# A change to a kernel

A Trainium2 kernel in raw Bass. Each change is traced through the code before it is run; then its result is given, and at the end why.

## The inputs

From the reference program:

~~~python
D_MODEL = 1024
BATCH = 1
SEQ = 256
DEPTH = 2
D_FF = 2816
FFN_RESID = 0.5
EPS = 1e-6
GM_WIDTH = 512
GM_GROUPS = 4
GM_GROUP_DIM = GM_WIDTH // GM_GROUPS
GM_CHUNK = 128
MLA_HEADS = 8
MLA_Q_RANK = 384
MLA_KV_RANK = 256
MLA_NOPE = 64
MLA_ROPE = 32
MLA_QK_DIM = MLA_NOPE + MLA_ROPE
MLA_V = 64
MLA_WIDTH = MLA_HEADS * MLA_V
ROPE_THETA = 10000.0
Q_BLOCK = 128
SSD_HEADS = 8
SSD_HEAD_DIM = 64
SSD_INNER = SSD_HEADS * SSD_HEAD_DIM
SSD_GROUPS = 2
SSD_STATE = 128
SSD_CONV = 4
SSD_CHUNK = 128
SSD_CONV_DIM = SSD_INNER + 2 * SSD_GROUPS * SSD_STATE
N_BRANCH = 3
BRANCH_WIDTH = 512
IN_WIDTHS = (2 * GM_WIDTH, MLA_Q_RANK, MLA_KV_RANK, MLA_ROPE, SSD_INNER, SSD_CONV_DIM, SSD_HEADS, N_BRANCH * D_MODEL)
IN_COLS = sum(IN_WIDTHS)
IN_OFFSETS = tuple(int(v) for v in np.cumsum(IN_WIDTHS)[:-1])
GRID_W = 64
CTX_LEN = 256
N_MIXERS = 4
MIX_RET, MIX_NAT, MIX_POOL, MIX_SWA = 0, 1, 2, 3
N_RET = len(range(MIX_RET, DEPTH, N_MIXERS))
NEG_INF = -1e30
ROPE_BASE = 10000.0
def setup_inputs(seed=0):
    out = dict(first_inputs(seed))
    for name, value in second_inputs(seed + 1).items():
        if name != "x":
            out[name + "_2"] = value
    return out
def setup_inputs(seed=0):
    import zlib
    import numpy as np
    out = dict(_drawn_inputs(seed))
    spreads = {}
    factors = {'gm_v_norm': 7.884,
     'mla_q_norm': 8.0,
     'mla_kv_norm': 6.185,
     'mla_q_gain': 8.0,
     'mla_k_gain': 8.0,
     'ssd_conv_b': 3.112,
     'b_mod_2': 6.347,
     'norm_g_2': 8.0,
     'ret_gn_g_2': 8.0,
     'nat_rpb_2': 64.0,
     'final_norm_g_2': 8.63}
    for name, (base, spread) in spreads.items():
        noise = np.random.default_rng([zlib.crc32(name.encode()), seed]).standard_normal(out[name].shape)
        drawn = base * np.exp(spread * noise) if base else spread * noise
        out[name] = jnp.asarray(drawn.astype(out[name].dtype))
    for name, factor in factors.items():
        out[name] = (out[name] * factor).astype(out[name].dtype)
    return out
~~~

## The kernel

This version passes the check below. Parts that the changes do not touch are left out, as marked.

~~~python
from contextlib import ExitStack
import concourse.bass as bass
from concourse import mybir
F32 = mybir.dt.float32
F32R = mybir.dt.float32r
I32 = mybir.dt.int32
ALU = mybir.AluOpType
ACT = mybir.ActivationFunctionType
AX = mybir.AxisListType.X
P = 128
D = 1024
KD = D // P
SEQ = 256
DEPTH = 2
# ... lines 15 to 29 left out
NRAW = 3
# ... lines 31 to 37 left out
NEXT_PART = {5: ((("nw", 0), 0), 0), 7: ((("nw", 0), 0), 1), 9: ((("nw", 1), 0), 0), 11: ((("nw", 1), 0), 1)}
KEEP_BUSY = {("mx", 0): (0, 8, 0), ("mx", 1): (0, 8, 0), ("f2", 0): (0, 10, 0), ("f2", 1): (0, 10, 0), ("f1", 1): (0, 8, 0),
             ("g1", 0): (0, 0, 10), ("r",): (0, 6, 10), ("g2", 0): (0, 0, 10), ("g1", 1): (0, 6, 10), ("n",): (0, 6, 10),
# ... lines 41 to 48 stand in the diff
    if name in (("f1", 0), ("last",)) or t != last_tile(name):
        return (("dve", 0, 512), ("act", 512, 512))
    return (("dve", 0, 256), ("dve", 256, 256), ("dve", 512, 256), ("act", 768, 256))
def scaled_part(name, t, k):
    return [c <= k * P < c + n for _, c, n in scaled_by(name, t)].index(True)
# ... lines 54 to 65 left out
C_IDENT, C_U, C_CAUSAL, C_ONES, C_NAT, C_FREQ, C_FLIP, C_END = (
    0, 128, 256, 384, 512, 576, 592, 720)
R_COS, R_SIN, R_DIST, R_END = 0, 256, 512, 1024
TWO_PI = 6.283185307179586
TP1, TP2 = 6.28125, 0.0019350051879882812
# ... lines 71 to 77 stand in the diff
            "lows_kept": "glow ulow", "probs": "pr npr", "probs_kept": "npT", "attended_hi": "yna", "scan": "cv dte expE expc st wexp", "squares": "ssa xn qkq"},
    "dve": {"parameters": "cols_copied angles lgx lg ctx_ready modc", "columns_hi": "xhv", "columns_lo": "xT yT ral rvl", "attended_lo": "yn",
# ... lines 80 to 86 stand in the diff
        for kind, stages in kinds.items() for stage in stages.split()}
class Ledger:
# ... lines 89 to 93 left out
    def sem(self, name):
        if name not in self.sems:
            self.sems[name] = self.ctx.enter_context(self.nc.semaphore(name))
        return self.sems[name]
# ... lines 98 to 111 left out
    def inc(self, stage, *key, also=(), frees=None):
        name = f"{self.name}_{KIND.get((self.name, stage), stage)}"
        n = self.l.count[name] = self.l.count.get(name, 0) + 1
        for event in ((stage, *key), *also):
            self.l.events[event] = (name, n)
        if frees is not None:
            self.l.freed[frees] = (name, n)
        return self.l.sem(name), 1
    def at(self, *event):
        return self.l.value(event)
# ... lines 122 to 124 left out
    def add(self, key, src, kt, n, by_columns=False):
# ... lines 126 to 135 left out
class Modulation:
    def __init__(self, slabs, w):
        self.halves, self.loads, self.steps, self.sums, self.rows, self.turns, self.columns = [], {}, {}, {}, {}, {}, {}
        for name, parts in MOD_PARTS.items():
            first, base = slabs.index[name, "gate", 0], len(self.halves)
            point = [mod_point(name, len(parts), i) for i in range(KD * len(parts))]
            for i, at in enumerate(point):
# ... lines 143 to 151 left out
                if k == KD - 1:
                    late = (1, 2, 3, 4) if name[0][0] == "g" else (2, 3, 5, 6)
# ... lines 154 to 157 left out
    def rows(m, k0, kt, c0, n):
        return m[k0 * P:(k0 + kt) * P, c0:c0 + n].rearrange("(k p) n -> p k n", p=P)
# ... lines 160 to 168 left out
        for half in range(2):
# ... lines 170 to 173 left out
        for half in range(2):
            s.add((("cq", l), half), rows(m, 4 * half, 4, CQ, 384), 4, 384)
        for half in range(2):
# ... lines 177 to 203 left out
        for half in range(2):
# ... lines 205 to 225 left out
    for half in range(2):
# ... lines 227 to 230 left out
def build(nc, w, consts, out, known):
    slabs = plan(w)
    mods = Modulation(slabs, w)
    with ExitStack() as ctx:
        L = Ledger(nc, ctx, known)
# ... lines 236 to 248 left out
        cst = place("cst", [P, C_FLIP])
        X = place("X", [P, 4, D])
        cols = place("cols", [P, 4, P])
        modc = place("modc", [P, DEPTH, 72, 2])
        scc = place("scc", [P, KD, 2])
        small = place("small", [P, 256])
        cs16 = place("cs16", [P, 2, 2, 16])
        aff = place("aff", [P, KD, 2])
# ... lines 257 to 263 left out
        KB = 1024
# ... lines 265 to 269 left out
        def arena(name, shape, off, dt=F32):
            t = nc.alloc_sbuf_tensor_at(name, list(shape), dt, offset=A0 + off)
            return t
        xn = arena("xn", [P, 4, D], 0)
        junk_v = arena("junk_v", [P, 512], -4 * KB)
        junk_a = arena("junk_a", [P, 512], -2 * KB)
        rowt = arena("rowt", [P, 4, P], 24 * KB)
        hh = arena("hh", [P, KF * 512], 0, F32R)
        hl = arena("hl", [P, KF * 512], 44 * KB, F32R)
        sg = arena("sg", [P, 2, 512], 88 * KB)
        us = arena("us", [P, 2, 512], 66 * KB)
        glow, ulow = arena("glow", [P, 512], 70 * KB), arena("ulow", [P, 512], 22 * KB)
        mraw = [arena(f"mraw{i}", [P, 2, D], (28 + 8 * i) * KB) for i in range(2)]
        macc = [arena(f"macc{i}", [P, 2, D], (72 + 8 * i) * KB) for i in range(2)]
# ... lines 284 to 289 stand in the diff
        xr = barena("xr", [P, 8, 259], 0)
        cv = barena("cv", [P, 8, 256], 9 * KB)
        xs = barena("xs", [P, 2, 512], 17 * KB)
# ... lines 293 to 301 left out
        cq = barena("cq", [P, 2, 384], 45 * KB)
        ckv = barena("ckv", [P, 2, 296], 48 * KB)
        wT = barena("wT", [P, 4, P], 51 * KB)
        ws = barena("ws", [P, 4, P], 53 * KB)
        merged = barena("merged", [P, 2, D], 55 * KB)
# ... lines 307 to 312 stand in the diff
        ckTh = barena("ckTh", [P, 2, 256], 23 * KB, F32R)
        ckTl = barena("ckTl", [P, 2, 256], 25 * KB, F32R)
        qk = barena("qk", [P, 2, 16, QK], 91 * KB)
# ... lines 316 to 334 left out
        Y = arena("Y", [P, 4, D], 54 * KB)
# ... lines 336 to 344 left out
        nt = arena("nt", [P, 512], 72 * KB)
# ... lines 346 to 350 left out
        ident = cst[:, C_IDENT:C_IDENT + P]
        upper = cst[:, C_U:C_U + P]
        ones = cst[:, C_ONES:C_ONES + P]
# ... lines 354 to 358 left out
        def unit(*key):
            return bank[L.known.bank_of[key]] if L.known else bank[0]
# ... lines 361 to 392 left out
        def stripe(t, n, l):
            return t[:, l, n * 512:(n + 1) * 512]
        def mirrored(a):
            return a.rearrange("p (a c) -> p a c", c=64)[:, :, ::-1]
        def view(tile, key):
            _, _, kt, n, _ = slabs.items[slabs.index[key]]
            return tile[:, 0:kt * n].rearrange("p (k n) -> p k n", n=n)
        def part_views(key, part):
            i = slabs.part_index[key, part]
            _, _, k0, kt, c0, n = slabs.parts[i]
# ... lines 403 to 415 left out
        def _(sp):
            e = Signals(L, "sp")
            def slab_range(a, b):
                for s in range(a, b):
                    key, src, _, _, _ = slabs.items[s]
                    if s >= NRAW:
                        old, _, _, _, parts = slabs.items[s - NRAW]
                        sp.wait_ge(*e.at("hi", old, parts - 1))
                        sp.wait_ge(*e.at("lo", old, parts - 1))
                    c0 = 0
                    for piece in pieces_of(src):
                        n = piece.shape[2]
                        sp.dma_start(view(raw[s % NRAW], key)[:, :, c0:c0 + n], piece).then_inc(landed[s % NRAW], 16)
                        c0 += n
                    for q in mods.loads.get(s, ()):
                        name, n, part = mods.halves[q]
                        if q >= 2:
                            sp.wait_ge(*e.at("mod_read", q - 2))
# ... lines 434 to 444 stand in the diff
            sp.dma_start(cst[:, P:C_FLIP], consts["cst"][:, P:C_FLIP]).then_inc(L.sem("cst_landed"), 16)
            slab_range(NRAW, slabs.index[("g", 0, 1, 1), 0])
            sp.dma_start(X[:, 2:4, :], w["ctx_2"][0].rearrange("(t p) n -> p t n", p=P)).then_inc(L.sem("ctx_landed"), 16)
            slab_range(slabs.index[("g", 0, 1, 1), 0], len(slabs.items))
            for t in range(2):
                for i, c in enumerate(OUT):
                    sp.wait_ge(*e.at("out_row", t, i))
                    sp.dma_start(out[0, t * P:(t + 1) * P, c], fo[:, t, c]).then_inc(L.sem("out_written"), 16)
            sp.wait_ge(L.sem("out_written"), 64)
# ... lines 454 to 456 left out
        def _(pe):
            e = Signals(L, "pe")
            def new(*key, ring="all"):
                u = RINGS[ring][L.units[ring] % len(RINGS[ring])]
                L.units[ring] += 1
                L.bank_of[key] = u
                if u in L.held:
                    pe.wait_ge(*L.reader_of(L.held[u]))
                L.held[u] = key
                return bank[u]
# ... lines 467 to 495 left out
            def feature_major_arriving(key, T, units, xh, xl, norm, ring):
                w = {0: split_ready(key, 0)}
                held = [new(*u, ring=ring) for u in units]
                for k in range(KD):
# ... lines 500 to 510 left out
                    for mc in range(2):
# ... lines 512 to 514 left out
                        if k == KD - 1:
                            also = [("used", key, mc)]
# ... lines 517 to 593 left out
            def rows_by_tile(keys, name, ps, xh, xl, k0, total, ring="all", ahead_of_tile=lambda t: None):
                tiles = sorted(ps)
                for t in tiles:
# ... lines 597 to 600 left out
                    for key in keys:
                        for part in range(slabs.items[slabs.index[key]][4]):
# ... lines 603 to 611 left out
                            if k == total:
                                m.then_inc(*e.inc(*name, t, also=used))
                            elif used:
                                m.then_inc(*e.inc("used", key, part))
            def token_major(keys, name, tiles, xh, xl, by_tile=0, ring="all", norm=None, ahead_of_tile=lambda t: None):
                ps = dict.fromkeys(tiles)
                total = sum(slabs.items[slabs.index[k]][2] for k in keys)
                k0 = 0
                for key in keys[:len(keys) - by_tile]:
# ... lines 621 to 627 stand in the diff
                else:
                    groups = (order[:-1], order[-1:]) if name in BEHIND_DOWN else (order,)
# ... lines 630 to 663 left out
            def ffn(name, T):
# ... lines 665 to 668 left out
                for g in range(GROUPS):
                    for half, part in enumerate(("gate", "up")):
                        if g == 9 and half == 1 and name in GATES_OF:
                            gate_row(GATES_OF[name])
                        first = name if g + half == 0 else None
                        if T == 256:
                            feature_pairs((name, part, g), (part, name, g), first)
                        else:
# ... lines 677 to 682 stand in the diff
                ring = "downs" if T == 256 else "all"
                for n in range(2):
# ... lines 685 to 691 left out
            def turn_parameters():
                pe.wait_ge(L.sem("cst_landed"), 16)
                pe.wait_ge(L.sem("params_landed"), L.all_params())
                pe.wait_ge(L.sem("norms_landed"), 16 * (GAIN_LOADS - 1))
                ps = new("cols", ring="params")
                for i in (1, 2, 3, 0):
# ... lines 698 to 709 stand in the diff
                    token_major([((name, l), 0), ((name, l), 1)], units, range(2), *xT[256], norm=norm, ring=ring)
                def gate_banks(br, n):
                    return {t: new("gp", l, br, n, t, ring="long" if br else "all") for t in range(2)}
# ... lines 713 to 778 left out
                        m.then_inc(*e.inc("op", l, h))
                turn_in(nm, 256)
# ... lines 781 to 786 stand in the diff
                    if i == 1:
                        turn_y(("cq", l), cq, 3, 256, ("cqn", l))
                        turn_y(("ck", l), ckv, 2, 256, ("ckn", l))
                project("z", ("zp", l))
                pe.wait_ge(*e.at("yT", ("cq", l), 2))
# ... lines 792 to 795 left out
                for k in range(2):
                    wh, wl = split_ready(("kv", l), k)
                    for n, t in ps:
                        m = mm3(ps[n, t][:, :], ckTh[:, k, t * P:(t + 1) * P], ckTl[:, k, t * P:(t + 1) * P],
                                wh[:, 0, n * 512:(n + 1) * 512], wl[:, 0, n * 512:(n + 1) * 512], k == 0, k == 1)
                        if k == 1:
                            also = [("used", ("kv", l), 1)] if n + t == 2 else []
# ... lines 803 to 1032 left out
        def first_slab(until, name):
            if name in FIRST:
                until(slabs.part_index[FIRST[name], 1])
# ... lines 1036 to 1049 left out
        def _(act):
            e = Signals(L, "act")
            split = [0]
            def until(s):
                while split[0] <= min(s, len(slabs.parts) - 1):
# ... lines 1055 to 1059 left out
                    src, hi, _ = part_views(key, part)
# ... lines 1061 to 1066 left out
            def squares(name, t, n):
                if n and squared_last(name, t):
                    return
                act.wait_ge(*e.at("X", name, t, n))
                if squared:
                    act.wait_ge(*e.at(*squared[-1]))
                squared.append(("ssa", name, t, n))
                A(junk_a[:, :], stripe(X, n, t), ACT.Square, scale=D ** -0.5,
                  accum_out=small[:, 4 * n + t:4 * n + t + 1]).then_inc(*e.inc("ssa", name, t, n))
# ... lines 1076 to 1079 left out
            def norm(name, T):
                def scaled(t):
                    act.wait_ge(*e.at("rstd", name, t))
                    if name == ("last",):
                        act.wait_ge(*e.at("by_gain", t))
                        A(fo[:, t, OUT[1]], fo[:, t, OUT[1]], ACT.Copy, scale=small[:, 8 + t:9 + t])\
                            .then_inc(*e.inc("out_row", t, 1))
                        return
                    for i, (engine, c, n) in enumerate(scaled_by(name, t)):
                        if engine == "act":
                            A(xn[:, t, c:c + n], X[:, t, c:c + n], ACT.Copy, scale=small[:, 8 + t:9 + t])\
                                .then_inc(*e.inc("xn", name, t, i))
                order, scales = tile_order(name, T), []
                if name == ("g2", 0):
# ... lines 1094 to 1098 left out
                    squares(name, 3, 1)
                    scaled(2)
# ... lines 1101 to 1110 stand in the diff
                        act.wait_ge(*e.at("used", (("f2", 1), "down", 1, 3), 1))
                    if scales and name in BEHIND_DOWN:
# ... lines 1113 to 1120 left out
            def turned(name, T, gain, bias):
                xTh = xT[T][0]
                act.wait_ge(*e.at("aff", name))
                if not bias:
                    for k in range(KD):
# ... lines 1126 to 1131 stand in the diff
                    for who in range(T // 256):
                        m = A(xn[:, 2 * who:2 * who + 2, k * P:(k + 1) * P],
                              unit("turn", name, k)[:, 256 * who:256 * who + 256].rearrange("p (t c) -> p t c", c=P),
                              ACT.Identity, scale=gain(k, who), bias=bias(k, who))
                    m.then_inc(*e.inc("xv", name, k, frees=("turn", name, k)))
            def turned_y(name, chunks, T, dst, gain=None):
                per = 512 // T
                for u in range((chunks + per - 1) // per):
                    act.wait_ge(*e.at("ty", name, u))
# ... lines 1141 to 1166 left out
            def short_hidden(name):
                def high(g):
                    act.wait_ge(*e.at("ht", name, g, 0))
                    A(hh[:, g * 512:g * 512 + 512], us[:, g % 2, :], ACT.Copy).then_inc(*e.inc("hhi", name, g, 0))
                for g in range(GROUPS):
# ... lines 1172 to 1175 left out
                    low_half(glow, "gate", name, g, "glow", "gsum")
                    behind(until, (name, "gate", g))
# ... lines 1178 to 1184 stand in the diff
                    behind(until, (name, "up", g))
                high(GROUPS - 1)
# ... lines 1187 to 1222 left out
            def parameters(g):
# ... lines 1224 to 1230 left out
                elif g == 4:
                    act.wait_ge(*e.at("lgx"))
                    A(lgs[:, 1, :], lgs[:, 1, :], ACT.Exp).then_inc(*e.inc("lge"))
                    act.wait_ge(L.sem("small_landed"), L.all_smalls())
# ... lines 1235 to 1239 left out
            def mixers(l):
                nm = ("mx", l)
                norm(nm, 256)
# ... lines 1243 to 1259 stand in the diff
                    if i == 0:
                        act.wait_ge(*e.at("xr0", l))
                    A(xr[:, 2 * i:2 * i + 2, 3:259], unit("xbc", l, i)[:, :].rearrange("p (m t) -> p m t", m=2),
                             ACT.Copy).then_inc(*e.inc("xr", l, i, frees=("xbc", l, i)))
# ... lines 1264 to 1269 left out
                for ch in range(6):
                    act.wait_ge(*e.at("conv", l, ch // 2))
                    A(cv[:, ch, :], cv[:, ch, :], ACT.Silu, bias=col(1, CVB + 8 * l + ch))
# ... lines 1273 to 1279 stand in the diff
                m.then_inc(*e.inc("cv", l))
                for n in range(2):
# ... lines 1282 to 1299 left out
                for n in (1, 0):
                    ahead(until, (("uv", l, n), 0))
                    squares_of(1 - n)
                    ahead(until, (("uv", l, n), 1))
# ... lines 1304 to 1310 stand in the diff
                act.wait_ge(*e.at("bt", l))
                A(btok[:, :, :], unit("bt", l)[:, 0:256].rearrange("p (g n) -> p g n", g=2), ACT.Copy).then_inc(*e.inc("btok", l, frees=("bt", l)))
                def sigmoids(br, n):
                    for t in range(2):
# ... lines 1315 to 1321 stand in the diff
                        attention(step + part, (("g", l, br, n), part // 2), part % 2)
                def scan_exps(c):
# ... lines 1324 to 1327 left out
                def head_turned(h):
                    act.wait_ge(*e.at("qkt", l, h))
                    A(qkT[h % 3][0:QK, :], unit("qkt", l, h)[0:QK, :], ACT.Copy).then_inc(*e.inc("qkT", l, h, frees=("qkt", l, h)))
# ... lines 1331 to 1544 left out
        def _(dve):
            e = Signals(L, "dve")
            chained = [0]
            def link(ins):
                chained[0] += 1
                ins.then_inc(L.sem("dve_chain"), 1)
                dve.wait_ge(L.sem("dve_chain"), chained[0])
# ... lines 1552 to 1559 left out
            V = nc.vector
            TT, TS, STT = V.tensor_tensor, V.tensor_scalar, V.scalar_tensor_tensor
# ... lines 1562 to 1565 left out
            def rstd(name, src, n, width):
                rstd_asked(name, src, n, width)
                dve.wait_ge(*e.at("rstd", name))
            def squares(name, t, n):
                dve.wait_ge(*e.at("X", name, t, n))
                a = stripe(X, n, t)
                link(V.tensor_tensor_reduce(junk_v[:, :], a, a, 1.0 / D, 0.0, ALU.mult, ALU.add,
                                            small[:, 4 * n + t:4 * n + t + 1]))
# ... lines 1574 to 1586 left out
            def mean_square(name, t):
                if squared_last(name, t):
                    return
                if squared_on_act(name, t):
                    dve.wait_ge(*e.at("ssa", name, t, 1))
                STT(small[:, t:t + 1], small[:, t:t + 1], EPS, small[:, 4 + t:5 + t], ALU.add, ALU.add)\
                    .then_inc(*e.inc("ms", name, t))
            def context_squares():
                nm = ("g1", 0)
# ... lines 1596 to 1603 left out
            def norm(name, T, rows=None, tiles=4):
                def scaled(t):
                    if t % 2 and (name, t) != (("g1", 0), 3) and name not in (("g2", 0), ("f1", 0)):
                        mean_square(name, t)
                    dve.wait_ge(*e.at("rstd", name, t))
                    for i, (engine, c, n) in enumerate(scaled_by(name, t)):
                        if engine == "dve":
                            TS(xn[:, t, c:c + n], X[:, t, c:c + n], small[:, 8 + t:9 + t], None, ALU.mult)\
                                .then_inc(*e.inc("xn", name, t, i))
                order, scales = tile_order(name, T), []
                if name == ("g2", 0):
# ... lines 1615 to 1624 left out
                    total(name, 3)
                    scaled(2)
# ... lines 1627 to 1641 stand in the diff
                        src, hi, _ = part_views(key, part)
                        V.tensor_copy(hi, src).then_inc(*e.inc("hi", key, part))
                    dve.wait_ge(*e.at("cols_copied", "first"))
                    return
                for t in order:
                    if name == ("g1", 0) and t == 2:
                        dve.wait_ge(*e.at("used", (("f2", 1), "down", 1, 3), 1))
# ... lines 1649 to 1665 left out
            def turned(name, T, gain, bias):
                xTh, xTl = xT[T]
                if bias:
                    def low(k):
                        dve.wait_ge(*e.at("xhv", name, k))
                        TT(tc(xTl, k), xn[:, 0:T // P, k * P:(k + 1) * P], tc(xTh, k).bitcast(F32), ALU.subtract)\
                            .then_inc(*e.inc("xT", name, k))
                    tc = lambda x, k: x[:, k, :].rearrange("p (t c) -> p t c", c=P)
                    for k in range(KD):
                        dve.wait_ge(*e.at("xv", name, k))
                        V.tensor_copy(tc(xTh, k), xn[:, 0:T // P, k * P:(k + 1) * P]).then_inc(*e.inc("xhv", name, k))
                        if k != 1:
                            low(max(k - 1, 0))
                    low(KD - 1)
                    first_slab(until, name)
                    return
                for k in range(KD):
# ... lines 1683 to 1690 stand in the diff
                    dve.wait_ge(*e.at("ty", name, u))
                    ps = unit("ty", name, u)
                    if gain is None:
# ... lines 1694 to 1696 left out
                        m.then_inc(*e.inc("yT", name, u, frees=("ty", name, u)))
# ... lines 1698 to 1752 left out
            def gate_columns(l):
# ... lines 1754 to 1758 left out
                m.then_inc(*e.inc("gcol", l))
            def summed(dst, low, part, name, g, kept, stage):
                dve.wait_ge(*e.at(kept, name, g))
                if stage == "usum" and g >= 2:
                    dve.wait_ge(*e.at("hidden", name, g - 2, 0))
                TT(dst.rearrange("p (m t) -> p m t", m=2), halves_of(part, name, g)[0],
# ... lines 1765 to 1770 stand in the diff
                    TT(hl[:, o:o + 512], us[:, g % 2, :], hh[:, o:o + 512].bitcast(F32), ALU.subtract)\
# ... lines 1772 to 1783 stand in the diff
                    mod_half(name, 2 * g + 1, 0)
                    summed(us[:, g % 2, :], ulow, "up", name, g, "ulow", "usum")
                    dve.wait_ge(*e.at("usum", name, g))
                    dve.wait_ge(*e.at("sg", name, g, 0))
                    TT(us[:, g % 2, :], us[:, g % 2, :], sg[:, g % 2, :], ALU.mult).then_inc(*e.inc("ht", name, g, 0))
# ... lines 1789 to 1791 left out
            def ffn(name, T, l=0, j=0, whos=(), nxt=None):
# ... lines 1793 to 1815 left out
                    if g == 8 and name in GATES_OF:
                        gate_columns(GATES_OF[name])
# ... lines 1818 to 1825 stand in the diff
                        TT(sg[:, t % 2, :], ps[:, :], stripe(gb, n, t // 2), ALU.mult)\
                            .then_inc(*e.inc("sgg", name, n, t, frees=("down", name, n, t)))
                        dve.wait_ge(*e.at("sgg", name, n, t))
                        TT(stripe(X, n, t), sg[:, t % 2, :], stripe(X, n, t), ALU.add)\
                            .then_inc(*e.inc("X", nxt, t, n))
# ... lines 1831 to 1842 left out
            def columns(i):
                dve.wait_ge(*e.at("cols"))
                also = [("aff", (n, l)) for n in ("f1", "mx", "f2") for l in range(DEPTH)][1:] if i == 0 else []
                first = 16 if i == 0 else 0
                V.tensor_copy(cols[:, i, first:ROWS[i]], unit("cols")[:, i * P + first:i * P + ROWS[i]])\
# ... lines 1848 to 1902 left out
            def mixers(l, rows):
                nm = ("mx", l)
# ... lines 1905 to 1910 left out
                def rank_norm(name, a, n, s):
                    for t in range(2):
                        dve.wait_ge(*e.at({"cq": "cq", "ck": "ckv"}[name], l, t))
                        link(sumsq(small[:, s + t:s + t + 1], a[:, t, 0:n], junk512[:, 0:n]))
                    rstd((name, l), small[:, s:s + 2], 2, n)
                    for t in range(2):
                        TS(a[:, t, 0:n], a[:, t, 0:n], small[:, s + 2 + t:s + 3 + t], None, ALU.mult).then_inc(*e.inc(name + "n", l, t))
                def steps_in():
                    for t in range(2):
                        m = TT(small[:, 16 + 8 * t:24 + 8 * t], ckv[:, t, 288:296], dtb[:, 0, l, :], ALU.add)
                    link(m)
                    link(TS(dte, dtv, -1.0, None, ALU.mult))
# ... lines 1923 to 1928 stand in the diff
                            src = xr[:, ch, tap:tap + 256]
                            if tap == 0:
# ... lines 1931 to 2090 left out
                def gate(br, n, step, between=lambda part: None):
                    for part in range(4):
                        attention(step + part, (("g", l, br, n), part // 2), part % 2)
                        between(part)
# ... lines 2095 to 2100 stand in the diff
                steps_in()
                ahead(until, ("xbc", l, 0))
# ... lines 2103 to 2180 left out
                def rows(t, n=1):
                    dve.wait_ge(*e.at("wop", l, n, t))
                    TT(stripe(X, n, t), unit("wop", l, n, t)[:, :], stripe(X, n, t), ALU.add)\
                        .then_inc(*e.inc("X", ("f2", l), t, n, frees=("wop", l, n, t)))
# ... lines 2185 to 2277 left out
            def rows(t, n=1):
                if n == 1 and t < 2:
                    row(3, t, n)
                    dve.wait_ge(*e.at("Y", 3, n, t))
                    TT(stripe(Y, n, t), stripe(Y, n, t), stripe(gbm, n, t // 2), ALU.mult).then_inc(*e.inc("Yg", 3, n, t))
                    dve.wait_ge(*e.at("Yg", 3, n, t))
                    gated(t, n, "X", ("g2", 0))
                    return
                dve.wait_ge(*e.at("rwp", 3, n, t))
                dve.wait_ge(*e.at("X3", "r", t, n))
                TT(stripe(Y, n, t), unit("rwp", 3, n, t)[:, :], stripe(gbm, n, t // 2), ALU.mult)\
                    .then_inc(*e.inc("Yg", 3, n, t, frees=("rwp", 3, n, t)))
                dve.wait_ge(*e.at("Yg", 3, n, t))
                gated(t, n, "X", ("g2", 0))
# ... lines 2292 to 2345 left out
                        m = V.tensor_reduce(small[:, o + s:o + s + 1], unit("nsp", i, s)[:, 256:512], AX, ALU.max)
# ... lines 2347 to 2380 left out
            def rows(t, n=1):
                dve.wait_ge(*e.at("nwp", n, t))
                dve.wait_ge(*e.at("gb", ("n",)))
                if n or t:
                    dve.wait_ge(*e.at("X", ("g2", 1), (t + 1) % 2, n if t else 0))
                TT(nt[:, :], unit("nwp", n, t)[:, :], stripe(gbn, n, 0), ALU.mult).then_inc(*e.inc("nt", n, t, frees=("nwp", n, t)))
                dve.wait_ge(*e.at("nt", n, t))
                TT(stripe(X, n, t), stripe(X, n, t), nt[:, :], ALU.add).then_inc(*e.inc("X", ("g2", 1), t, n))
# ... lines 2389 to 2418 left out
                nc.gpsimd.tensor_tensor(dst, src, minus_half.to_broadcast([P, n]), ALU.pow).then_inc(*e.inc("rstd", name))
# ... lines 2420 to 2498 left out
                nc.gpsimd.tensor_tensor(y, y, stripe(gbm, n, t // 2), ALU.mult).then_inc(*e.inc("Yg", 2, n, t))
                pool.wait_ge(*e.at("Yg", 2, n, t))
                nc.gpsimd.tensor_tensor(x, x, y, ALU.add).then_inc(*e.inc("X3", "r", t, n))
# ... lines 2502 to 2542 left out
    cst = np.zeros((P, C_END), np.float32)
# ... lines 2544 to 2549 left out
    first = np.clip(c - 8, 0, 48)
# ... lines 2551 to 2578 left out
        consts = {name: dram(f"const_{name}_dram") for name in tables}
        out = nc.dram_tensor("out_dram", (1, SEQ, D), F32, kind="ExternalOutput").ap()
        return nc, build(nc, w, consts, out, known)
    _, ledger = written(None)
    nc, _ = written(ledger)
    r = _run(nc, [arrays], core_ids=[0])
    return r.results[0]["out_dram"]
~~~

## The check

Each version is built for the chip and then run in the instruction-level simulator with its race detector on. The run must end, and the outputs must be finite and agree with the reference within bounds. A version can fail by a data race, a semaphore race, a deadlock, NaN or inf, wrong values, a read of memory that it has not written, or a refusal by the build. The simulator fills memory that was never written with NaN and refuses most reads of bytes that still belong to an earlier tile.

## Change 1, to the kernel above

~~~diff
--- before.py
+++ after.py
@@ -41,8 +41,11 @@
              ("g2", 1): (14, 6, 0), ("f1", 0): (8, 2, 0)}
 def squared_on_act(name, t):
     return t % 2 == 1 or name == ("g2", 0)
+LATE = {("f1", 0): (0, 1), ("f1", 1): (1,), ("f2", 0): (1,), ("f2", 1): (1,), ("mx", 0): (1,), ("mx", 1): (1,)}
+def late(name, t):
+    return t in LATE.get(name, ())
 def squared_last(name, t):
-    return name != ("f1", 0) and t == last_tile(name)
+    return name not in LATE and name != ("f1", 0) and t == last_tile(name)
 def last_tile(name):
     return 3 if NEXT_T[name] == 512 else 1
 def scaled_by(name, t):
@@ -71,7 +74,7 @@
 TP3 = TWO_PI - TP1 - TP2
 KINDS = {
     "pe": {"projected": "xbc dtp zp uvp cqp ckvp gp bp qp kvp wop rqp rkp rvp rgp rwp nqp nkp nvp nwp",
-           "turned": "turn ty xst bt wst qkt cols modtp", "scores": "sc rap", "probs_turned": "ptp nptp", "neighbour_scores": "nsp",
+           "factors": "frow", "turned": "turn ty xst bt wst qkt cols modtp", "scores": "sc rap", "probs_turned": "ptp nptp", "neighbour_scores": "nsp",
            "attended": "op nop rop", "scan_sums": "csb csp cbp spp", "scan_out": "yd stp yo"},
     "act": {"projection_kept": "xr z uv cq ckv xs btok q kv rqc rkc rv rg Y0 nq nk nv gate_rows",
             "columns_hi": "xv xh yh qkT pT rah", "gate_row": "grow", "parameters": "sincos lge alog scc_half scc", "mod_rows": "modrow",
@@ -80,7 +83,7 @@
             "scan_in": "dtr dtn conv daU csc dec wlog rope", "scan_weights": "diff_half cbm MT xdd ra",
             "scan_rows": "yd_in yo_in yc gvn cqn ckn ya qkr rn ry",
             "merged": "merged mtmp", "attention_max": "nmax nnm", "probs_scaled": "nps", "attended": "yb_head",
-            "residual": "X X3 sgg nt Y Yg", "mean_square": "ms half_ms", "gate_cols": "gcol", "norm_cols": "aff wT", "sums_kept": "gsum usum"},
+            "residual": "X X3 sgg nt Y Yg", "mean_square": "ms half_ms", "gate_cols": "gcol", "norm_cols": "aff wT", "factors": "fcol factor half_factor gscaled", "sums_kept": "gsum usum"},
     "pool": {"rstd": "rstd", "three_heads": "Yg X3", "padding": "xr0", "keys_rope": "kpe", "bias": "nbias"},
 }
 KIND = {(engine, stage): kind for engine, kinds in KINDS.items()
@@ -284,6 +287,7 @@
         modrow = vgain
         gcol = vgain[:, 0:48]
         grow = vgain[0:48, P:2 * P]
+        factor = arena("factor", [P, 256], -8 * KB)
         gb = nc.alloc_sbuf_tensor_at("gb", [P, 2, D], F32, offset=A0 - 16 * KB)
         def barena(name, shape, off, dt=F32):
             return nc.alloc_sbuf_tensor_at(name, list(shape), dt, offset=B0 + off)
@@ -307,6 +311,7 @@
         gates = [barena("gates01", [P, 2, D], 63 * KB)] * 2 + [barena("gates2", [P, 2, D], 9 * KB)]
         ytT = [(barena(f"yth{i}", [P, 4, 256], 71 * KB + 8 * i * KB, F32R),
                 barena(f"ytl{i}", [P, 4, 256], 75 * KB + 8 * i * KB, F32R)) for i in range(2)]
+        mx_factor = barena("mx_factor", [P, P], 33 * KB)
         tmp = barena("tmp", [P, 2, 512], 87 * KB)
         cqTh = barena("cqTh", [P, 3, 256], 17 * KB, F32R)
         cqTl = barena("cqTl", [P, 3, 256], 20 * KB, F32R)
@@ -434,11 +439,11 @@
                         if name not in (("f1", 0), ("f1", 1), ("g1", 0)) and n < 2:
                             sp.wait_ge(*e.at("turn", name, KD - 1))
                         sp.dma_start(mraw[q % 2][:, :, :], part).then_inc(mod_landed[q % 2], 16)
+            sp.dma_start(cst[:, 0:P], consts["cst"][:, 0:P]).then_inc(L.sem("ident_landed"), 16)
             for t in range(2):
                 sp.dma_start(X[:, t, :], w["x"][0, t * P:(t + 1) * P, :]).then_inc(L.sem(f"x{t}_landed"), 16)
                 for n in range(2):
                     L.events["X", ("f1", 0), t, n] = (f"x{t}_landed", 16)
-            sp.dma_start(cst[:, 0:P], consts["cst"][:, 0:P]).then_inc(L.sem("ident_landed"), 16)
             dst, src = next(row_loads())
             sp.dma_start(dst, src).then_inc(L.sem("gains_landed"), 16)
             slab_range(0, NRAW)
@@ -621,7 +626,42 @@
                     k0 = rows_by(key, name, ps, xh, xl, k0, total, norm=norm, ring=ring)
                 if by_tile:
                     rows_by_tile(keys[len(keys) - by_tile:], name, ps, xh, xl, k0, total, ring, ahead_of_tile)
+            def turn_late(name):
+                ps = {}
+                def turned(t, k):
+                    if k not in ps:
+                        ps[k] = new("turn", name, k, ring="turns")
+                    if late(name, t):
+                        pe.wait_ge(*e.at("X", name, t, k // 4))
+                    else:
+                        pe.wait_ge(*e.at("xn", name, t, scaled_part(name, t, k)))
+                    m = pe.transpose(ps[k][:, t * P:(t + 1) * P], (X if late(name, t) else xn)[:, t, k * P:(k + 1) * P], ident)
+                    if t == 1:
+                        m.then_inc(*e.inc("turn", name, k))
+                if name == ("f1", 0):
+                    for t in range(2):
+                        for k in range(KD):
+                            turned(t, k)
+                    pe.wait_ge(L.sem("gains_landed"), 16)
+                    m = pe.transpose(ps[0][:, 256:272], rowt[0:16, 0, :], ident[0:16, 0:16])
+                    m.then_inc(*e.inc("first_cols"))
+                    return
+                for k in range(4):
+                    for t in range(2):
+                        turned(t, k)
+                for t in range(2):
+                    for k in range(4, KD):
+                        turned(t, k)
+            def row_of_factors(name):
+                ps = new("frow", name, ring="mods")
+                for t in LATE[name]:
+                    pe.wait_ge(*e.at("fcol", name, t))
+                    m = pe.matmul(ps[:, t * P:(t + 1) * P], xn[:, 1, t * P:(t + 1) * P], ident, start=True, stop=True)
+                m.then_inc(*e.inc("frow", name))
             def turn_in(name, T):
+                if name in LATE:
+                    turn_late(name)
+                    return
                 order, ps = tile_order(name, T), []
                 if name == ("g1", 0):
                     groups = order[:2], order[2:3], order[3:]
@@ -677,6 +717,8 @@
                             feature_major((name, part, g), T, [(part, name, g, i) for i in range(2)], *xT[T], norm=first)
                         if name == ("f1", 0) and g + half == 0:
                             turn_parameters()
+                        if name in LATE and g + half == 0:
+                            row_of_factors(name)
                         mod_sums(name, 2 * g + half, T)
                 hv = (hh[:, 0:KF * T].rearrange("p (k t) -> p k t", t=T),
                       hl[:, 0:KF * T].rearrange("p (k t) -> p k t", t=T))
@@ -698,12 +740,6 @@
                     m = pe.transpose(ps[:, i * P:i * P + ROWS[i]], rowt[0:ROWS[i], i, :], ident[0:ROWS[i], 0:ROWS[i]])
                 m.then_inc(*e.inc("cols"))
             pe.wait_ge(L.sem("ident_landed"), 16)
-            first_columns = new("first_cols")
-            for _ in range(12):
-                pe.transpose(first_columns[:, P:2 * P], ident, ident)
-            pe.wait_ge(L.sem("gains_landed"), 16)
-            m = pe.transpose(first_columns[:, 0:16], rowt[0:16, 0, :], ident[0:16, 0:16])
-            m.then_inc(*e.inc("first_cols"))
             def mixers(l):
                 nm = ("mx", l)
                 def project(name, units, norm=None, ring="all"):
@@ -781,6 +817,7 @@
                 L.units["pairs"] = 0
                 project("cq", ("cqp", l), nm, ring="pairs")
                 project("ckv", ("ckvp", l), ring="pairs")
+                row_of_factors(nm)
                 L.units["all"] = 4
                 for i in range(4):
                     feature_major(("xbc", l, i), 256, [("xbc", l, i)], *xT[256])
@@ -1101,10 +1138,12 @@
                     first_slab(until, name)
                     scaled(3)
                     return
-                if name == ("f1", 0):
-                    squares(name, 1, 1)
-                    for t in order:
-                        scaled(t)
+                if name in LATE:
+                    if name == ("f1", 0):
+                        squares(name, 1, 1)
+                        return
+                    scaled(0)
+                    first_slab(until, name)
                     return
                 for t in order:
                     if name == ("g1", 0) and t == 2:
@@ -1126,6 +1165,8 @@
                         act.wait_ge(*e.at("turn", name, k))
                         A(xTh[:, k, :], unit("turn", name, k)[:, 0:256], ACT.Copy, scale=gain(k, 0))\
                             .then_inc(*e.inc("xh", name, k))
+                    if name != ("f1", 0):
+                        squares(name, 1, 1)
                     return
                 for k in range(KD):
                     act.wait_ge(*e.at("turn", name, k))
@@ -1178,7 +1219,7 @@
                     if name == ("f1", 0):
                         parameters(g)
                     ahead(until, (name, "up", g))
-                    act.wait_ge(*e.at("gsum", name, g))
+                    act.wait_ge(*e.at("gscaled" if name in LATE else "gsum", name, g))
                     A(sg[:, g % 2, :], sg[:, g % 2, :], ACT.Silu).then_inc(*e.inc("sg", name, g, 0))
                     mod_rows(name, 2 * g + 1)
                     low_half(ulow, "up", name, g, "ulow", "usum")
@@ -1243,17 +1284,21 @@
                 turned(nm, 256, gain1(NORMX + 8 * l), None)
                 def after(key, part):
                     until(slabs.part_index[key, part] + NSPLIT)
+                def late_factor(t):
+                    return small[:, 9:10] if t else 1.0
                 def both(name):
                     for half in range(2):
                         ahead(until, ((name, l), half))
                 both("cq")
                 for t in range(2):
                     act.wait_ge(*e.at("cqp", l, t))
-                    A(cq[:, t, :], unit("cqp", l, t)[:, 0:384], ACT.Copy).then_inc(*e.inc("cq", l, t, frees=("cqp", l, t)))
+                    if t:
+                        act.wait_ge(*e.at("rstd", nm, t))
+                    A(cq[:, t, :], unit("cqp", l, t)[:, 0:384], ACT.Copy, scale=late_factor(t)).then_inc(*e.inc("cq", l, t, frees=("cqp", l, t)))
                 both("ckv")
                 for t in range(2):
                     act.wait_ge(*e.at("ckvp", l, t))
-                    A(ckv[:, t, :], unit("ckvp", l, t)[:, 0:296], ACT.Copy).then_inc(*e.inc("ckv", l, t, frees=("ckvp", l, t)))
+                    A(ckv[:, t, :], unit("ckvp", l, t)[:, 0:296], ACT.Copy, scale=late_factor(t)).then_inc(*e.inc("ckv", l, t, frees=("ckvp", l, t)))
                 for i in range(4):
                     ahead(until, ("xbc", l, i))
                     act.wait_ge(*e.at("xbc", l, i))
@@ -1273,7 +1318,7 @@
                 ahead(until, (("z", l), 1))
                 for t in range(2):
                     act.wait_ge(*e.at("zp", l, t))
-                    A(z[:, t, :], unit("zp", l, t)[:, :], ACT.Silu).then_inc(*e.inc("z", l, t, frees=("zp", l, t)))
+                    A(z[:, t, :], unit("zp", l, t)[:, :], ACT.Silu, scale=late_factor(t)).then_inc(*e.inc("z", l, t, frees=("zp", l, t)))
                 for ch in range(6, 8):
                     act.wait_ge(*e.at("conv", l, 3))
                     m = A(cv[:, ch, :], cv[:, ch, :], ACT.Silu, bias=col(1, CVB + 8 * l + ch))
@@ -1304,7 +1349,7 @@
                     for t in range(2):
                         act.wait_ge(*e.at("uvp", l, n, t))
                         dst = gv if n else gu
-                        A(dst[:, t, :], unit("uvp", l, n, t)[:, :], ACT.Gelu).then_inc(*e.inc("uv", l, n, t, frees=("uvp", l, n, t)))
+                        A(dst[:, t, :], unit("uvp", l, n, t)[:, :], ACT.Gelu, scale=late_factor(t)).then_inc(*e.inc("uv", l, n, t, frees=("uvp", l, n, t)))
                 for t in range(2):
                     act.wait_ge(*e.at("xst", l, t))
                     A(xs[:, t, :], unit("xst", l, t)[:, :], ACT.Copy).then_inc(*e.inc("xs", l, t, frees=("xst", l, t)))
@@ -1315,7 +1360,7 @@
                         act.wait_ge(*e.at("gp", l, br, n, t))
                         if br == 1:
                             act.wait_ge(*e.at("merged", l, 0, n, t))
-                        A(stripe(gates[br], n, t), unit("gp", l, br, n, t)[:, :], ACT.Sigmoid)\
+                        A(stripe(gates[br], n, t), unit("gp", l, br, n, t)[:, :], ACT.Sigmoid, scale=late_factor(t))\
                             .then_inc(*e.inc("gate_rows", l, br, n, t, frees=("gp", l, br, n, t)))
                 def gate(br, n, step):
                     for part in range(4):
@@ -1627,15 +1672,20 @@
                     scaled(3)
                     first_slab(until, name)
                     return
+                if name in LATE and name != ("f1", 0):
+                    rows(0)
+                    squares(name, 0, 1)
+                    mean_square(name, 0)
+                    scaled(0)
+                    rows(1)
+                    return
                 if name == ("f1", 0):
                     squares(name, 0, 1)
                     for t in order:
                         mean_square(name, t)
                     dve.wait_ge(*e.at("first_cols"))
-                    V.tensor_copy(cols[:, 0, 0:16], unit("first_cols")[:, 0:16])\
-                        .then_inc(*e.inc("cols_copied", "first", also=[("aff", name)], frees=("first_cols",)))
-                    for t in order:
-                        scaled(t)
+                    V.tensor_copy(cols[:, 0, 0:16], unit("turn", name, 0)[:, 256:272])\
+                        .then_inc(*e.inc("cols_copied", "first", also=[("aff", name)]))
                     key = slabs.items[0][0]
                     dve.wait_ge(*arrival(key))
                     for part in range(2):
@@ -1683,8 +1733,25 @@
                     dve.wait_ge(*e.at("xh", name, k))
                     STT(xTl[:, k, :], unit("turn", name, k)[:, 0:256], gain(k, 0), xTh[:, k, :].bitcast(F32),
                         ALU.mult, ALU.subtract).then_inc(*e.inc("xT", name, k, frees=("turn", name, k)))
-                    if k == (1 if name[0] == "mx" else KD - 1):
+                    if k == 1 and name[0] == "mx":
                         first_slab(until, name)
+                if name != ("f1", 0):
+                    mean_square(name, 1)
+                if name[0] != "mx":
+                    first_slab(until, name)
+            def factor_columns(name):
+                if name == ("f1", 0):
+                    dve.wait_ge(L.sem("cst_landed"), 16)
+                for t in LATE[name]:
+                    dve.wait_ge(*e.at("rstd", name, t))
+                    if name[0] != "mx":
+                        TS(small[:, 60 + t:61 + t], small[:, 8 + t:9 + t], 0.5, None, ALU.mult).then_inc(*e.inc("half_factor", name, t))
+                    TS(xn[:, 1, t * P:(t + 1) * P], ones, small[:, 8 + t:9 + t], None, ALU.mult).then_inc(*e.inc("fcol", name, t))
+            def factor_row(name, dst):
+                t = LATE[name][0]
+                dve.wait_ge(*e.at("frow", name))
+                V.tensor_copy(dst[:, :], unit("frow", name)[:, t * P:2 * P]).then_inc(*e.inc("factor", name, frees=("frow", name)))
+                dve.wait_ge(*e.at("factor", name))
             def turned_y(name, chunks, T, dsth, dstl, gain=None):
                 per = 512 // T
                 for u in range((chunks + per - 1) // per):
@@ -1765,6 +1832,11 @@
                    low.rearrange("p (m t) -> p m t", m=2), ALU.add).then_inc(*e.inc(stage, name, g))
                 L.freed[(part, name, g, 0)] = L.events[(stage, name, g)]
             def short_hidden(name):
+                def scaled_gate(g):
+                    n = P * len(LATE[name])
+                    v = sg[:, g % 2, :].rearrange("p (m t) -> p m t", m=2)[:, :, 256 - n:256]
+                    dve.wait_ge(*e.at("gsum", name, g))
+                    TT(v, v, factor[:, 0:n].unsqueeze(1).to_broadcast([P, 2, n]), ALU.mult).then_inc(*e.inc("gscaled", name, g))
                 def low(g):
                     dve.wait_ge(*e.at("hhi", name, g, 0))
                     o = g * 512
@@ -1772,12 +1844,18 @@
                         .then_inc(*e.inc("hidden", name, g, 0))
                 for g in range(GROUPS):
                     ahead(until, (name, "gate", g))
+                    if g == 0 and name in LATE:
+                        factor_columns(name)
                     if name == ("f1", 0):
                         parameters(g)
                     mod_half(name, 2 * g, 0)
                     if g:
                         low(g - 1)
                     summed(sg[:, g % 2, :], glow, "gate", name, g, "glow", "gsum")
+                    if name in LATE:
+                        if g == 0:
+                            factor_row(name, factor[:, 0:P * len(LATE[name])])
+                        scaled_gate(g)
                     behind(until, (name, "gate", g))
                     mod_half(name, 2 * g, 1)
                     ahead(until, (name, "up", g))
@@ -1818,8 +1896,10 @@
                 def rows(t, n=1):
                     dve.wait_ge(*e.at("down", name, n, t))
                     ps = unit("down", name, n, t)
+                    if late(name, t):
+                        dve.wait_ge(*e.at("half_factor", name, t))
                     if not whos:
-                        STT(stripe(X, n, t), ps[:, :], 0.5, stripe(X, n, t), ALU.mult, ALU.add)\
+                        STT(stripe(X, n, t), ps[:, :], small[:, 60 + t:61 + t] if late(name, t) else 0.5, stripe(X, n, t), ALU.mult, ALU.add)\
                             .then_inc(*e.inc("X", nxt, t, n, frees=("down", name, n, t)))
                     else:
                         dve.wait_ge(*e.at("gb", name))
@@ -1923,6 +2003,10 @@
                     TT(dte, dte, dtv, ALU.min).then_inc(*e.inc("dtn", l))
                 def convolution(i):
                     dve.wait_ge(*e.at("xr", l, i))
+                    if i == 0:
+                        factor_row(nm, mx_factor)
+                    v = xr[:, 2 * i:2 * i + 2, 3 + P:3 + 256]
+                    link(TT(v, v, mx_factor[:, :].unsqueeze(1).to_broadcast([P, 2, P]), ALU.mult))
                     for tap in range(4):
                         for ch in (2 * i, 2 * i + 1):
                             wc = col(1, CVW + 32 * l + 8 * tap + ch)
@@ -2095,6 +2179,7 @@
                 ahead(until, (("cq", l), 0))
                 ahead(until, (("cq", l), 1))
                 ahead(until, (("ckv", l), 0))
+                factor_columns(nm)
                 rank_norm("cq", cq, 384, 208)
                 ahead(until, (("ckv", l), 1))
                 rank_norm("ck", ckv, 256, 212)
~~~

### Trace

1. Hunks in order.
- `LATE`, `late` and `squared_last` mark tile 1 as late (both tiles for `("f1",0)`). No buffer is touched.
- `KINDS` gives PE a "factors" semaphore for `frow`, and DVE one for `fcol factor half_factor gscaled`.
- `factor` is 1 KiB at A0-8 KiB, and `mx_factor` is 512 B at B0+33 KiB.
- The identity load moves ahead of the X loads.
- `turn_late` uses eight "turns" units, and `row_of_factors` uses one "mods" unit. `first_columns` and the 12 warming transposes go.
- ACT and DVE norms drop tile 1's scaling and move its squares and `mean_square`.
- Silu waits for `gscaled`. The mixer copies take `scale=late_factor(t)`.
- DVE gains `factor_columns`, `factor_row`, `scaled_gate`, a down multiplier in small[:,60:62], and a multiply in `convolution`.

2. Algebra of the FFN. With x = X·r, gate and up both carry r. The gate is multiplied by r before Silu, up is left raw, and down is linear in up. So `small[:, 60 + t:61 + t]` = 0.5·r per token row supplies the missing factor. In rows the token is the partition, so a [P,1] scalar is right. For `("f1",0)` both columns 60 and 61 are written. The branch with `whos` does not use the factor; whether any LATE name passes `whos` lies in unprinted calls.

3. Algebra of the mixer. cq, ckv (dt included), z, uv and the gates are token-major, and each evacuation has `late_factor(t)`: 1.0 for t=0 and small[:,9:10] for t=1. `xbc` is feature-major. xr holds token j at column 3+j, so `3 + P:3 + 256` is exactly tokens 128..255. i=0 covers channels 0,1 and i=3 covers 6,7. The multiply precedes the taps and is linked. Every projection printed in this part is covered.

4. Is `frow` the right orientation? lhsT is `xn[:, 1, t*P:(t+1)*P]`, whose row p holds r[p] in every column. lhsT.T @ ident gives out[c,p] = r[p], the factor along the free axis on all partitions. For `("f1",0)` there are two start=True matmuls in one bank. By the Trainium skill's PSUM page the second clears bits, not data, and neither accumulates, so columns 0:128 survive. For the others t=1 fills 128:256, and `factor_row` reads `t * P:2 * P` with t=1, the same 128 columns.

5. `scaled_gate`: n=256 for `("f1",0)`, so the slice is 0:256; n=128 otherwise, so it is 128:256 in each of two blocks. It waits for `gsum`, and `factor_row` waited for `factor` at g=0. ACT's Silu waits for `gscaled`. At g=1 and the last group the factor is already resident. Closed.

6. Does `fcol` in xn[:,1,0:256] meet hh? xn row 1 begins at byte 4096 of the arena, and hh group g at 2048·g, so group 2 lands on it. ACT writes `hhi` for g=2 only after `ht` 2. DVE issues that after `dve.wait_ge(*e.at("frow", name))` at g=0, so PE has finished reading.

7. Raw X as transpose source: `pe.wait_ge(*e.at("X", name, t, k // 4))` matches 512-column stripes, four chunks each. For tile 0 the `scaled_by` parts are dve 0:512 and act 512:1024, and `scaled(0)` on each engine posts its part. X is rewritten only after `down` or `wop`, which follow the projections and so the turns. ACT's late square of X(1,1) is covered because DVE waits `ssa` in `mean_square(name, 1)`.

8. `first_cols` now sits in turn bank 0 at columns 256:272. Could ACT read 0:256 while PE writes or DVE reads there? ACT begins with `act.wait_ge(*e.at("aff", name))`, and aff is posted by the DVE copy of those columns, itself behind `first_cols`. DVE reads the turn only after `xh`. So the three engines take the bank in turn. The removed `frees=("first_cols",)` goes with the removed `new`; the bank is freed at `xT` 0, later on DVE.

9. Identity for those transposes: `pe.wait_ge(L.sem("ident_landed"), 16)` stays in the kernel body before the first transposes are called. `gains_landed` is waited for before rowt is turned. `ones` on DVE has the `cst_landed` wait for `("f1",0)`. Both covered.

10. Cycle around rstd of tile 1 in f1/f2/mx. ACT does turned, then the square; DVE does all `xT`, then `mean_square`; pool does rstd. ACT's turned needs only PE transposes, which need X and xn(0). DVE issues `rows(1)` after `scaled(0)`, which depends on tile 0 alone. ACT's cq copy waits for rstd after its own square is issued. Acyclic, with pool's own waiting lines left out.

11. Eight turn banks: `new` may wait for banks held by down units, which are freed by DVE rows. Those precede any DVE wait on turns or `xh`. A "turns" ring with fewer than eight banks would overwrite a unit or stall, and RINGS is left out.

12. `frow` bank in the mixer: the reader is `factor_row` in `convolution(0)`, behind `xr` 0, so behind `xbc` 0. If "mods" named the bank that `L.units["all"] = 4` gives `xbc` 0, PE would wait for itself. The banks of xbc 2 and 3 would be harmless, since these may wait for convolution 0. The ring's contents are left out; this is the sharpest open point.

13. In FFN group 0, DVE does factor_columns, parameters, mod_half, gsum, factor_row. PE's gate 0 does not need DVE's factor work, and `row_of_factors` needs only `fcol`. The order agrees unless unseen `mod_half` waits for a `mod_sums` queued behind the frow bank.

14. Space and sharing. gb ends at A0-8 KiB (8 KiB from -16) and junk_v begins at -4 KiB, so `factor` clears both; vgain's place is left out. Neighbours at B0+33 KiB are left out too. `mx_factor` is last read in convolution 3, before ACT's `conv` 3 wait, so it would conflict only with something written earlier, such as z. Columns 60 and 61 of small have no visible other user.

15. Same-engine order: `half_factor`, `fcol`, `factor` and `gsum` results are each waited for by semaphore before reading, which the Trainium skill's VectorE page requires for reads after writes. The factors count rises only from DVE's in-order queue. small[:,9] is rewritten for f2 only after residual rows that depend on the sigmoids.

16. Weighing: scaling, layout and printed waits all close. What remains is placement in unprinted lines (mods ring, 33 KiB, vgain). The riskiest new access is the write of `first_cols` beside the turn in bank 0, closed by ACT's wait for `aff`. The forecast is a pass, with a deadlock over the frow bank or a race on a placed buffer as the alternatives.

Verdict before the run: it passes the check (chance of passing: 75 in 100).

### Result

The version passed the check.

## Why change 1 passed

A near version failed with a data race:

~~~text
RaceCondition: Single-core race (core 0)
READ(cst_60) without proper synchronization with prior op WRITE(cst_60) that updates cst_landed to 16, but this READ only waited on cst_landed >= 0. The prior op is SDMA packets on HWDGE queue of SP (qSPDynamicHW) engines 0,1,2,3,4,5,6,7,8,9,10,11,12,13,14,15 (#7 on engine 0).
Prior Instruction I-173 :  SP DMACopy out=[dt.float32@cst_60_set+128:[[592, 128], [1, 464]]] in=[dt.float32@const_cst_dram_set+128:[[720, 128], [1, 464]]] queue=qSPDynamicHW mode=Copy oob_is_err=True cce_op=AluOpType.bypass single_packet=False ant_dge_precooked=True  update:S[cst_landed]+=16
[cut]
~~~

From that version to this one:

~~~diff
--- before.py
+++ after.py
@@ -1741,4 +1741,6 @@
                     first_slab(until, name)
             def factor_columns(name):
+                if name == ("f1", 0):
+                    dve.wait_ge(L.sem("cst_landed"), 16)
                 for t in LATE[name]:
                     dve.wait_ge(*e.at("rstd", name, t))
~~~

The easiest place to break was the new DVE read of `ones` in `factor_columns(("f1", 0))`. `ones` is `cst[:, C_ONES:C_ONES + P]`, columns 384 to 511. The SP load of `cst[:, P:C_FLIP]`, columns 128 to 591, writes them and raises `cst_landed` by 16.

The other printed waits that DVE passes here do not order that load. `rstd` depends on the X squares, and `gains_landed`, which PE waits for, belongs to another load. PE's own `cst_landed` wait in `turn_parameters` comes before `row_of_factors`, but DVE reaches `fcol` before it waits for `frow`.

The near version lacks only `dve.wait_ge(L.sem("cst_landed"), 16)` under `if name == ("f1", 0):`. Its message names the write as offset 128, 464 elements of a 592-element row, and says the read waited only on `cst_landed >= 0`. The reading instruction is cut from the message. The `fcol` scaling that takes `ones` is the likely one, since it is the added DVE read right behind the missing wait.

The rule comes from the message, and the Trainium skill's DMA page agrees: only the full increment of 16 means the data has landed. The later LATE names follow on the same DVE queue, behind this wait. Chip behaviour was not run.

The trace in hindsight. Step 9 decided it: "`ones` on DVE has the `cst_landed` wait for `("f1",0)`". Step 16 ranked the `first_cols` bank as riskiest, while the near run failed on the read that step 9 had closed.

A false step. Step 10 says "ACT's turned needs only PE transposes"; `turned` also has `act.wait_ge(*e.at("aff", name))`. For `("f1", 0)` that event comes from DVE's copy after `first_cols`, which does not need tile 1's rstd, so the graph stays acyclic. The order in step 10, ACT's square after `turned` and DVE's `mean_square` after all `xT`, also does not hold for `("f1", 0)`: there both run in `norm`, before `turned`. That is harmless, since they need only X.

Steps 2, 11, 12, 13 and 14 left points open on unprinted lines: `whos`, the rings, `mod_half`, vgain and the 33 KiB neighbours. The pass settles these for the simulator.

To carry over. When a change gives an engine a new early read of a constant loaded by DMA, check that this engine itself waits, directly or through a chain, for that load's full increment before the read. Another engine's later wait does not cover it.
